# A change to a kernel

A Trainium2 kernel in raw Bass. Each change is traced through the code before it is run; then its result is given, and at the end why.

## The inputs

From the reference program:

~~~python
D_MODEL = 1024
BATCH = 1
SEQ = 512
DEPTH = 1
CHUNK = 64
QBLOCK = 128
PEER_BLOCK = 128
D_MIX = D_MODEL
SSD_WIDTH = D_MIX // 2
SSD_HEAD_DIM = 64
SSD_HEADS = SSD_WIDTH // SSD_HEAD_DIM
SSD_GROUPS = 2
SSD_HPG = SSD_HEADS // SSD_GROUPS
SSD_STATE = 128
SSD_CONV = 4
SSD_CONV_CH = SSD_WIDTH + 2 * SSD_GROUPS * SSD_STATE
DIFF_WIDTH = D_MIX - SSD_WIDTH
DIFF_HEAD_DIM = 64
DIFF_HEADS = DIFF_WIDTH // (2 * DIFF_HEAD_DIM)
ROPE_THETA = 10000.0
IN_WIDTH = SSD_WIDTH + SSD_CONV_CH + SSD_HEADS + 3 * DIFF_WIDTH
PEER_HEADS = 8
PEER_NKEYS = 128
PEER_EXPERTS = PEER_NKEYS * PEER_NKEYS
PEER_TOPK = 16
PEER_QDIM = 256
PEER_HALF = PEER_QDIM // 2
PLE_DIM = 256
EPS = 1e-6
kernel_name = "hybrid_ssd_diffattn_peer_block"
~~~

The reference program's inputs, by name, type and shape:

~~~text
x: float32 [1, 512, 1024]
p: float32 [1, 1, 512, 256]
positions: int32 [1, 512]
norm_mix_g: float32 [1, 1024]
w_in: float32 [1, 1024, 3080]
conv_w: float32 [1, 4, 1024]
conv_b: float32 [1, 1024]
dt_bias: float32 [1, 8]
a_log: float32 [1, 8]
d_skip: float32 [1, 8]
ssd_norm_g: float32 [1, 512]
q_norm_g: float32 [1, 64]
k_norm_g: float32 [1, 64]
lam_vecs: float32 [1, 4, 64]
diff_norm_g: float32 [1, 128]
w_out: float32 [1, 1024, 1024]
norm_ffn_g: float32 [1, 1024]
peer_wq: float32 [1, 1024, 2048]
peer_k1: float32 [1, 128, 128]
peer_k2: float32 [1, 128, 128]
peer_u: float32 [1, 16384, 1024]
peer_v: float32 [1, 16384, 1024]
ple_proj: float32 [1, 256, 1024]
ple_norm_g: float32 [1, 1024]
ple_gate_norm_g: float32 [1, 1024]
ple_gate_w: float32 [1, 1024, 1024]
~~~

## The kernel

This version passes the check below. Parts that the changes do not touch are left out, as marked.

~~~python
import collections
import functools
import math
from contextlib import ExitStack
import numpy as np
import concourse.bass as bass
from concourse import mybir
F32 = mybir.dt.float32
F32R = mybir.dt.float32r
I32 = mybir.dt.int32
BF16 = mybir.dt.bfloat16
U32 = mybir.dt.uint32
ALU = mybir.AluOpType
ACT = mybir.ActivationFunctionType
AX = mybir.AxisListType
P = 128
T = 512
D = 1024
# ... lines 19 to 21 left out
SSD_H, SSD_G, SSD_N, SSD_W = 8, 2, 128, 512
# ... lines 23 to 27 left out
PH, NK, TOPK = 8, 128, 16
LISTS = 2 * PH
PAIRS = PH * TOPK
CAND = sum(TOPK // (i + 1) for i in range(TOPK))
# ... lines 32 to 34 left out
CAND_FIRST = sum(ni * nj for _, ni, _, nj in BLOCKS[:4])
assert CAND_FIRST == sum(FIRST // (i + 1) for i in range(FIRST)) and CAND == sum(ni * nj for _, ni, _, nj in BLOCKS)
# ... lines 37 to 48 left out
K_ID, K_TRI, K_NEG, K_IOTA, K_URO, K_NRO, K_INV = 0, 128, 256, 384, 512, 640, 704
K_END = 736
R_DTB, R_ALOG, R_DSK, R_QG, R_KG, R_LAM, R_DG, R_SG = 0, 8, 16, 24, 88, 152, 408, 536
R_END = 1048
C_MIX, C_FFN, C_GATE, C_CW, C_CB = 0, 8, 16, 24, 56
C_END = 64
UR = 4
U_FIRST = 4
H_AT = 6
# ... lines 58 to 71 stand in the diff
XK = PAIRS // XG
DS = DT - XT
E_AT, Z_AT, Z_EARLY = 8, 12, 2
DOT_AT = (3, 4, 5, 6, 8, 9, 10, 11, 12, 13)
def reached(eng, sem, value):
    if not (isinstance(value, int) and value <= 0):
        eng.wait_ge(sem, value)
class Line:
    def __init__(self, eng, sem):
        self.eng, self.sem, self.count, self.last = eng, sem, {}, None
    def did(self, ins, sem=None):
        sem = sem or self.sem
        n = self.count[id(sem)] = self.count.get(id(sem), 0) + 1
        ins.then_inc(sem, 1)
        self.last = (sem, n)
    def settle(self):
        self.eng.wait_ge(*self.last)
def col(ap, i):
    return ap[:, i:i + 1]
def spread_last(ap, n):
    return ap.unsqueeze(len(ap.shape)).to_broadcast([*ap.shape, n])
# ... lines 93 to 101 left out
class Weights:
    WIDTH = 256
    PIECE = 2
    def __init__(self, sb, new_sem, tag, count, raw=None, hi=None, lo=None, first_in_pieces=False):
        self.count, self.pieces = count, DC // self.PIECE if first_in_pieces else 1
        ring = lambda name, dtype: [t[:, 1 - i, :, :] for t in [sb(f"{tag}_w_{name}", [P, 2, DC, self.WIDTH], dtype)] for i in range(2)]
# ... lines 108 to 136 left out
    def cut_one(self, pool, n):
# ... lines 138 to 143 left out
        pool.tensor_tensor(self.lo[s], self.raw[s], self.hi[s].bitcast(F32), ALU.subtract).then_inc(self.lo_ready[s], 1)
# ... lines 145 to 180 left out
        last = pe.matmul(out, left(0, d), right(1, d), start=False, stop=(d == DC - 1))
# ... lines 182 to 188 left out
    for half in range(2):
# ... lines 190 to 289 left out
        last = pe.matmul(out, lo[:, d * P:(d + 1) * P], dense(hn_hi, d), start=False, stop=(d == DC - 1))
    return last
class Banks:
    def __init__(self, psum, tiles, sems, done, skip=0):
        self.psum, self.sems, self.done, self.skip = psum, sems, done, skip
        self.index, self.place, self.before = {}, {}, {}
        turn, last = collections.Counter(), {}
        for n, (name, ready, value, ring) in enumerate(tiles):
# ... lines 298 to 301 left out
    def end(self, *name):
        return self.done, self.index[name] + 1 - self.skip
    def at(self, *name):
# ... lines 305 to 313 left out
def mixer_and_retrieval(nc, shared, io, h_dram, e_dram, hx_dram):
    h = shared["h"]
    con, cols = shared["con"], shared["cols"]
    hn_hi, hn_lo, hn_at = (shared[k] for k in ("hn_hi", "hn_lo", "hn_at"))
# ... lines 318 to 325 left out
    with ExitStack() as ctx:
        sb = lambda n, s, d=F32: ctx.enter_context(nc.sbuf_tensor(n, s, d))
# ... lines 328 to 339 left out
        psum = shared["psum"]
        bank = Banks(psum, mixer_tiles(), sem, sem["pe_tile"])
# ... lines 342 to 350 left out
        weights.last_products([bank.end(name, half * TB + TB - 1) for name in "qkv" for half in range(2)]
                              + [bank.end("xbc", 2 * n + 1) for n in range(XBC_C // 2)] + [bank.end("e", 2 * TB - 1)]
                              + [bank.end("z", half * TB + TB - 1) for half in range(2)]
                              + [(sem["attn_summed"], TB), bank.end("h", TB - 1)]
                              + [(sem["attn_summed"], 2 * TB), bank.end("h", 2 * TB - 1)]
# ... lines 356 to 369 left out
        at = lambda n, s, kb, d=F32: nc.alloc_sbuf_tensor_at(n, s, d, offset=hn_at + kb * KB)
# ... lines 371 to 428 left out
        def _(sp):
# ... lines 430 to 474 left out
            sp.dma_start(hx_dram, xn(TB - 1)[P - XT:P, :]).then_inc(sem["late_stored"], 16)
            sp.wait_ge(sem["late_stored"], 16)
        @block.gpsimd
        def _(pool):
# ... lines 479 to 483 left out
            pool.tensor_tensor(wdt_lo[:, :, :], wdt[:, :, :], wdt_hi[:, :, :].bitcast(F32), ALU.subtract).then_inc(sem["wdt_lo_ready"], 1)
# ... lines 485 to 488 left out
            for s in range(U_FIRST):
                pool.wait_ge(hi_ready[s], 1)
                pool.tensor_tensor(u_lo[:, s, :], u_raw[:, s, :], u_hi[:, s, :].bitcast(F32), ALU.subtract).then_inc(lo_ready[s], 1)
        @block.tensor
        def _(pe):
            def tile_done(ins):
                ins.then_inc(sem["pe_tile"], 1)
# ... lines 496 to 534 left out
            def score_unit(i):
                b, hh = units[i]
                kend = (b + 1) * P
                pair = [bank.take(pe, "s", i, c) for c in range(2)]
# ... lines 539 to 709 left out
        def _(act):
# ... lines 711 to 713 left out
            for t in range(TB):
                act.wait_ge(x_loaded[t], 16)
                me.did(act.activation(mix[:, t, :], x_in[:, t, :], ACT.Square, accum_out=col(ss, t)), sem["sumsq_ready"])
                me.settle()
                me.did(act.activation(col(root, t), col(ss, t), ACT.Sqrt, scale=1.0 / D, bias=eps), sem["root_ready"])
            act.wait_ge(sem["cols_loaded"], 16)
            for c in range(DC):
                src = bank.filled(act, "xT", c)
                me.did(act.activation(nT_hi[:, c, :], src, ACT.Copy, scale=col(cols, C_MIX + c)), sem["high_ready"])
            act.wait_ge(sem["sine_asked"], 1)
            me.did(act.activation(ang[:, 3, :, :], ang[:, 0, :, :], ACT.Sin, scale=0.5), sem["sine_ready"])
            me.did(act.activation(ang[:, 4, :, :], ang[:, 0, :, :], ACT.Sin), sem["sine_ready"])
            for i in range(4 * TB):
# ... lines 727 to 731 left out
                me.did(act.activation(qks[:, 1, i, :], qks[:, 2, i, :], ACT.Sqrt, scale=1.0 / HD, bias=eps), sem["qkroot_ready"])
            me.did(act.copy(dtT, bank.filled(act, "dtT", 0)[0:SSD_H, :]), sem["dtT_ready"])
# ... lines 734 to 737 left out
            for i in range(2 * TB):
                src = bank.filled(act, "v", i)[:, 0:256]
                half, t = i // TB, i % TB
                me.did(act.copy(v[:, t, half * 256:(half + 1) * 256], src), sem["v_ready"])
                if i == TB - 1:
                    act.wait_ge(sem["abs_ready"], 1)
                    me.did(act.activation(dts[:, X_B, :, :], dts[:, X_A, :, :], ACT.Exp, scale=-1.0), sem["edt_ready"])
            for i in range(2 * DIFF_H):
                src = bank.filled(act, "qkT", i)
                if i < DIFF_H:
                    me.did(act.activation(qkT[:, i, :], src, ACT.Copy, scale=HD ** -0.5), sem["qkT_ready"])
                else:
                    me.did(act.copy(qkT[:, i, :], src), sem["qkT_ready"])
            for c in range(PC):
                me.did(act.copy(pT_hi[:, c, :], bank.filled(act, "pT", c)), sem["pThi_ready"])
            def take_layer_input(j):
                src = bank.filled(act, "e", j)
                me.did(act.copy(e[:, j // 2, (j % 2) * 512:(j % 2) * 512 + 512], src), sem["e_ready"])
# ... lines 756 to 758 left out
            for i in range(len(units) + 2):
# ... lines 760 to 771 left out
                if Z_AT < i <= Z_AT + TB:
                    t = i - Z_AT - 1
                    me.did(act.copy(zs[:, t, 0:256], bank.filled(act, "z", t)[:, 0:256]), sem["z_copied"])
# ... lines 775 to 781 left out
                if 0 <= i - 2:
                    b, hh = units[i - 2]
                    src = bank.filled(act, "o", i - 2)
                    me.did(act.activation(qn[:, b, 0, hh * P:(hh + 1) * P], src[:, 0:P], ACT.Copy, scale=red[:, (i - 2) % 8, 6:7]), sem["o_ready"])
                    if i - 2:
                        act.wait_ge(sem["o_squared"], i - 2)
                    me.did(act.activation(ropeA[:, 0, 0:P], src[:, 0:P], ACT.Square, scale=red[:, (i - 2) % 8, 6:7],
                                          accum_out=col(ssq, 8 + i - 2)), sem["o_squared"])
# ... lines 790 to 792 left out
            me.did(act.activation(rootq[:, 8:24], ssq[:, 8:24], ACT.Sqrt, scale=1.0 / (P * OUT_SCALE ** 2), bias=eps_out), sem["fin_root"])
# ... lines 794 to 801 left out
            for c in range(DC // 2):
                me.did(act.copy(yd[0][:, c, :], bank.filled(act, "yTd", c)), sem["high_ready"])
            act.wait_ge(sem["e_stored"], 16 * TB)
            def decays(t):
                src = bank.filled(act, "xsT", t)
                me.did(act.copy(xs[:, t, :], src), sem["xs_ready"])
                src = bank.filled(act, "bc", t)
                me.did(act.copy(btok[:, t, :], src[:, 0:SSD_G * SSD_N]), sem["btok_ready"])
                me.did(act.activation(dts[:, X_NCS, t, :], src[:, 256:256 + SSD_H], ACT.Copy, scale=-1.0), sem["ncs_ready"])
# ... lines 811 to 824 left out
            def square_scan(t):
# ... lines 826 to 828 left out
                for g in range(SSD_G):
                    gs = slice(g * 256, (g + 1) * 256)
                    me.did(act.activation(ropeB[:, t % 2, gs], mix[:, t, gs], ACT.Square, accum_out=col(ssq, 2 * t + g)), sem["ssd_sums"])
            decays(0)
            decays(1)
            for t in range(Z_EARLY, TB):
                me.did(act.copy(zs[:, t, 256:512], bank.filled(act, "z", TB + t)[:, 0:256]), sem["z_copied"])
# ... lines 836 to 841 left out
            for t in range(1, TB):
                square_scan(t)
                if t >= TB - 2:
                    a, b = (0, TB - 1) if t == TB - 2 else (TB - 1, TB)
                    act.wait_ge(sem["ssd_sums"], 2 * b)
                    me.did(act.activation(rootq[:, 2 * a:2 * b], ssq[:, 2 * a:2 * b], ACT.Sqrt, scale=SSD_G / SSD_W, bias=eps), sem["ssd_root"])
            for c in range(DC // 2):
                me.did(act.copy(nT_hi[:, c, :], bank.filled(act, "yTs", c)), sem["high_ready"])
            act.wait_ge(sem["e_sums"], 1)
            me.did(act.activation(rootq[:, 24:28], rstdq[:, 24:28], ACT.Sqrt, scale=1.0 / D, bias=eps), sem["e_root"])
            for i in range(2 * TB):
# ... lines 853 to 856 left out
                if half:
                    act.wait_ge(sem["hsum_ready"], t + 1)
                    me.did(act.activation(hst[:, 2, t:t + 1], hst[:, 0, t:t + 1], ACT.Sqrt, scale=1.0 / D, bias=eps), sem["hroot_ready"])
            for c in range(DC):
                src = bank.filled(act, "hnT", c)
                me.did(act.activation(hn_hi[:, c, :], src, ACT.Copy, scale=col(cols, C_FFN + c)), sem["hhigh_ready"])
            weights.unused(act, N_Q - 1)
            def round_rows(s):
                act.wait_ge(tile_loaded[s], 16)
                act.copy(u_hi[:, s, :], u_raw[:, s, :]).then_inc(hi_ready[s], 1)
            for f in range(LISTS):
                src = bank.filled(act, "pq", f)
                me.did(act.copy(qx[:, f, :], src), sem["qT_ready"])
# ... lines 870 to 874 left out
            for s in range(2):
                act.wait_ge(tile_used[s], 1)
                act.activation(acts[:, s, 0:DS], psum[:, s, 0:DS], ACT.Gelu).then_inc(act_ready[s], 1)
        @block.vector
        def _(dve):
# ... lines 880 to 885 left out
            for t in range(TB):
# ... lines 887 to 889 left out
                me.did(dve.tensor_scalar(mix[:, t, :], x_in[:, t, :], col(rstd, t), None, ALU.mult), sem["xn_ready"])
# ... lines 891 to 917 left out
            for j in range(2):
                a0 = R_LAM + 128 * j
                me.did(dve.tensor_tensor_reduce(ropeA[:, 0, 64 * j:64 * j + 64], rows[:, a0:a0 + 64], rows[:, a0 + 64:a0 + 128], 1.0, 0.0,
                                                ALU.mult, ALU.add, col(lam, j)), None if j == 0 else sem["lam_asked"])
            me.settle()
            for i in range(4 * TB):
# ... lines 924 to 926 left out
                me.did(dve.tensor_reduce(qks[:, 2, i, :], sqj[:, 0:256].rearrange("p (h d) -> p h d", d=HD), AX.X, ALU.add), sem["qksum_ready"])
# ... lines 928 to 939 left out
                step(dve.tensor_tensor(qn[:, t, w, half * 256:(half + 1) * 256].rearrange("p (h d) -> p h d", d=HD),
                                       ra.rearrange("p (h d) -> p h d", d=HD), spread_last(qks[:, 3, i, :], HD), ALU.mult), sem["qk_ready"])
            DT = lambda i: dts[:, i, :, :]
# ... lines 943 to 946 left out
            step(dve.tensor_tensor(DT(X_DT), src[:, 0:32].rearrange("p (t n) -> p t n", t=TB), bias, ALU.add), sem["dtraw_done"])
            step(dve.scalar_tensor_tensor(DT(X_A), DT(X_DT), -1.0, DT(X_DT), ALU.mult, ALU.max), sem["abs_ready"])
# ... lines 949 to 965 left out
            for c in range(PC):
                dve.wait_ge(sem["pThi_ready"], c + 1)
                me.did(dve.tensor_tensor(pT_lo[:, c, :], bank.at("pT", c), pT_hi[:, c, :].bitcast(F32), ALU.subtract), sem["pT_ready"])
# ... lines 969 to 976 left out
            def find_maxima(i):
# ... lines 978 to 983 left out
                for c in range(2):
                    me.did(dve.tensor_reduce(red[:, i % 8, c:c + 1], bank.at("s", i, c)[:, 0:kend], AX.X, ALU.max, negate=True), sem["bias_ready"])
# ... lines 986 to 1010 left out
            for c in range(DC // 2):
                dve.wait_ge(sem["high_ready"], DC + c + 1)
                me.did(dve.tensor_tensor(yd[1][:, c, :], bank.at("yTd", c), yd[0][:, c, :].bitcast(F32), ALU.subtract), sem["nT_ready"])
            h8 = lambda ap: ap.rearrange("p (h d) -> p h d", d=HD)
            def prepare(t):
# ... lines 1016 to 1018 left out
                step(dve.tensor_tensor(h8(xdt[t % 2]), h8(xs[:, t, :]), spread_last(dts[:, X_DT, t, :], HD), ALU.mult), sem["xdt_ready"])
# ... lines 1020 to 1023 left out
                for g in range(SSD_G):
                    me.did(dve.tensor_tensor(Mt[t % 2][:, g * HPG:(g + 1) * HPG, :], decs[t % 2][:, g, :, :],
                                             cb[:, g * P:(g + 1) * P].unsqueeze(1).to_broadcast([P, HPG, P]), ALU.mult), sem["m_ready"])
# ... lines 1027 to 1065 left out
            for c in range(DC // 2):
                dve.wait_ge(sem["high_ready"], DC + DC // 2 + c + 1)
                me.did(dve.tensor_tensor(nT_lo[:, c, :], bank.at("yTs", c), nT_hi[:, c, :].bitcast(F32), ALU.subtract), sem["nT_ready"])
            dve.wait_ge(sem["e_ready"], 4 * TB)
            me.did(dve.tensor_reduce(rstdq[:, 24:28], ssq[:, 24:32].rearrange("p (t a) -> p t a", a=2), AX.X, ALU.add), sem["e_sums"])
# ... lines 1071 to 1073 left out
            for half in range(2):
                for t in range(TB):
# ... lines 1076 to 1078 left out
                    if half:
                        dve.wait_ge(sem["hsq_ready"], TB + t + 1)
                        me.did(dve.tensor_reduce(hst[:, 0, t:t + 1], hsq[:, t, 0:2], AX.X, ALU.add), sem["hsum_ready"])
# ... lines 1082 to 1085 left out
            for c in range(DC):
                dve.wait_ge(sem["hhigh_ready"], c + 1)
                me.did(dve.scalar_tensor_tensor(hn_lo[:, c, :], bank.at("hnT", c), col(cols, C_FFN + c), hn_hi[:, c, :].bitcast(F32),
                                                ALU.mult, ALU.subtract), sem["hn_ready"])
# ... lines 1090 to 1108 left out
                    me.did(dve.max_index(besti[:, t, f, 8:16], best[:, t, f, 8:16], s_cur[:, t, :]))
            me.settle()
    new_sem.free()
def experts_and_embedding(nc, new_sem, shared, io, act_dram, gate_dram, h_dram, e_dram, hx_dram, xi_dram, xa_dram, out):
    con, hn_hi, hn_lo, scores, h = (shared[k] for k in ("con", "hn_hi", "hn_lo", "scores", "h"))
    best, besti = shared["best"], shared["besti"]
    hn_row = h[:, TB - 1, :]
    OPS = 3 + 2 * len(BLOCKS) + 5 * PH + 2 + 6 + 4
# ... lines 1117 to 1123 stand in the diff
        S = lambda n: new_sem("s_" + n)
        ring = lambda n, k: [S(f"{n}{i}") for i in range(k)]
# ... lines 1126 to 1136 stand in the diff
        in_loaded, wg_ready, whi_ready, wlo_ready = (ring(n, 2) for n in ("in_loaded", "wg_ready", "whi_ready", "wlo_ready"))
        vrow_loaded, vrow_added = ring("vrow_loaded", UR), ring("vrow_added", UR)
# ... lines 1139 to 1148 stand in the diff
        sb("s_tiles", [P, 3 * UR * D])
        raw, hi, lo = (shared[k] for k in ("raw", "hi", "lo"))
        assert raw_at == shared["ring_at"]
        more_at = nc.sbuf_base
        more_row = sb("s_more_row", [P, 1, D])
        acts = shared["acts"]
        assert nc.sbuf_base == shared["ring_at"] + 3 * UR * D * 4 + D * 4
        sb("s_acts", [P, UR, DT])
        w_at = nc.sbuf_base
        w_hi = sb("s_whi", [P, 2, UR, DT], F32R)
        w_lo = sb("s_wlo", [P, 2, UR, DT], F32R)
        late_rows = nc.alloc_sbuf_tensor_at("s_late_rows", [P, U_RING - TB, D], F32, offset=w_at + UR * DT * 4)
        hn_x = nc.alloc_sbuf_tensor_at("s_hn_x", [P, D], F32, offset=w_at)
        x_ids = nc.alloc_sbuf_tensor_at("s_x_ids", [P, PAIRS], U32, offset=w_at + D * 4)
        rows = [h[:, s, :] for s in range(TB - 1)] + [more_row[:, 0, :]] + [late_rows[:, s, :] for s in range(U_RING - TB)]
        gtile_at = nc.sbuf_base
        gtile = sb("s_gtile", [P, 2, NK, GT])
        work = gtile[:, :, :, :].rearrange("p a i t -> p a (i t)")
        match = [work[:, 0, 0:PH * FIRST * n].rearrange("p (h k c) -> p h k c", h=PH, k=FIRST) for n in (CAND_FIRST, CAND)]
        after_match = work[:, 0, PH * FIRST * CAND:]
        top = after_match[:, 0:PAIRS].rearrange("p (h k) -> p h k", h=PH)
        idi = after_match[:, 2 * PAIRS:4 * PAIRS].rearrange("p (j n) -> p j n", j=2).bitcast(I32)
        expert = psum[:, 2, 3 * PAIRS:4 * PAIRS].bitcast(I32)
        cut = {}
        bestf = work[:, 1, 0:LISTS * TOPK].rearrange("p (l k) -> p l k", l=LISTS)
        for name, bank, at_col, n in (("left", 2, 0, PAIRS), ("leftf", 2, PAIRS, PAIRS), ("cand0", 3, 0, PH * CAND),
# ... lines 1175 to 1189 stand in the diff
        hold = sb("s_hold", [P, 1])
        u_row = sb("s_u_row", [P, PAIRS], U32)
        v_row = sb("s_v_row", [P, PAIRS], U32)
        w0 = sb("s_w0", [P, PAIRS])
        dots = sb("s_dots", [P, PAIRS])
        x_row = sb("s_x_row", [P, XK], U32)
        x_dots = sb("s_x_dots", [P, XK])
        x_acts = sb("s_x_acts", [P, XT])
        in_a = sum(DOTS_T) + DOTS_FREE
        x_from = in_a + DOTS_M
        x_till = x_from + XK
        row_of = lambda q: (x_row, q - x_from) if x_from <= q < x_till else (u_row, q if q < x_from else q - XK)
        pos = sb("s_pos", [P, PH, TOPK], U32)
        found = sb("s_found", [P, TB, 3, PAIRS])
        zsum = sb("s_zsum", [P, 2, TB * PH])
        hn_at, scores_at = shared["hn_at"], shared["hn_at"] + 32 * KB
        at = lambda name, shape, offset, dtype=F32: nc.alloc_sbuf_tensor_at(name, shape, dtype, offset=offset)
        W = [P, DC, Weights.WIDTH]
        e = at("e_e", [P, TB, D], hn_at)
        g_weights = Weights(
            sb, new_sem, "e", 4,
            raw=[at(f"e_w_raw{i}", W, hn_at + (16 + 8 * i) * KB)[:, :, :] for i in range(2)],
            hi=[at("e_w_hi0", W, gtile_at + 16 * KB, F32R)[:, :, :], at("e_w_hi1", W, scores_at, F32R)[:, :, :]],
            lo=[at("e_w_lo0", W, gtile_at + 24 * KB, F32R)[:, :, :], at("e_w_lo1", W, scores_at + 8 * KB, F32R)[:, :, :]])
        gain = at("e_gain", [P, D], more_at)
        junk = at("e_junk", [P, D], scores_at + 16 * KB)
# ... lines 1216 to 1230 left out
        bank = Banks(psum, tiles, sem, sem["pe_tile"], skip=8)
        g_weights.last_products([(sem["half_summed"], TB), bank.end("g", TB - 1), (sem["half_summed"], 2 * TB), bank.end("g", 2 * TB - 1)])
        v_rows = io["v_t"].rearrange("i p d -> (i p) d")
        ident, iota = con[:, K_ID:K_ID + P], con[:, K_IOTA:K_IOTA + P]
        block = ctx.enter_context(nc.Block())
        @block.sync
        def _(sp):
# ... lines 1238 to 1240 left out
            def load_value(g, s):
                sp.wait_ge(lo_ready[s], g + turns)
# ... lines 1243 to 1246 left out
            def load_weights(g, par, used):
                reached(sp, wlo_ready[par], used)
                sp.dma_start(a_in[:, par, :, :], act_dram[bass.ds(g * UR, UR)].rearrange("i p t -> p i t")).then_inc(in_loaded[par], 16)
                sp.dma_start(g_in[:, par, :, :, :], gate_dram[:, :, bass.ds(g * UR, UR), :].rearrange("g p i t -> p g i t")).then_inc(in_loaded[par], 16)
            def load_scores(it, s):
                sp.wait_ge(lo_ready[s], it)
                sp.dma_start(raw[:, s, :], io["u_t"][it * UR + s]).then_inc(tile_loaded[s], 16)
                store_acts(it * UR + (s - UR), s, it)
            for g in range(XG):
                sp.dma_start(hn_x[g * XT:(g + 1) * XT, :], hx_dram).then_inc(hx_loaded, 16)
            sp.wait_ge(ones_set, 1)
            with sp.Fori(1, turns - 1) as it:
# ... lines 1259 to 1272 stand in the diff
                    for k in range(UR):
                        sp.wait_ge(act_stored[k], 16 * 2)
                    load_weights(1, 1, 0)
                store_acts(n_steps - UR + s, s, turns)
            for s in range(UR):
                sp.wait_ge(act_stored[s], 16 * turns)
            load_values(1)
            def load_groups(i):
# ... lines 1281 to 1284 left out
            with sp.Fori(1, H_AT) as i:
# ... lines 1286 to 1291 left out
            with sp.Fori(H_AT + TB - 1, turns // 2) as i:
                load_groups(i)
            g_weights.load(sp, 0, io["w_gate"][0])
            for k in range(UR):
                sp.wait_ge(vrow_loaded[k], 16 * turns)
            g_weights.load(sp, 1, io["w_gate"][1])
            for k in range(UR):
                sp.wait_ge(vrow_added[k], turns)
# ... lines 1300 to 1303 left out
            for i, (half, t, c0, c1) in enumerate(parts):
                cs = slice(half * 512 + c0, half * 512 + c1)
# ... lines 1306 to 1309 left out
        def _(pool):
            pair_no = 0
            def low_part(n):
                s, it = n % UR, n // UR
                pool.wait_ge(hi_ready[s], it + 1)
                reached(pool, tile_used[s], it)
                pool.tensor_tensor(lo[:, s, :], raw[:, s, :], hi[:, s, :].bitcast(F32), ALU.subtract).then_inc(lo_ready[s], 1)
            def gather():
                nonlocal pair_no
                q, s = pair_no, pair_no % U_RING
                if q == 0:
                    pool.wait_ge(rows_known, 2)
                if q == x_from:
                    pool.wait_ge(x_loaded, 16)
                ids, c = row_of(q)
                reached(pool, dotted[s], q // U_RING)
                pool.indirect_dma_start(rows[s], None, io["u_rows"], bass.IndirectOffsetOnAxis(ap=ids[:, c:c + 1], axis=0),
# ... lines 1327 to 1337 stand in the diff
                while pair_no < due(n):
                    gather()
            assert pair_no == PAIRS + XK
            def gather_values(n):
                k, g = n % UR, n // UR
                reached(pool, vrow_added[k], g)
                pool.indirect_dma_start(vrows[:, k, :], None, v_rows, bass.IndirectOffsetOnAxis(ap=v_row[:, n:n + 1], axis=0),
# ... lines 1345 to 1347 left out
            pool.wait_ge(tile_used[UR - 1], turns)
# ... lines 1349 to 1354 left out
            for par in range(2):
                pool.wait_ge(wg_ready[par], turns)
            g_weights.cut_one(pool, 0)
            for par in range(2):
                pool.wait_ge(wlo_ready[par], turns // 2)
# ... lines 1360 to 1362 left out
        def _(pe):
            def score(it, s):
                pe.wait_ge(hi_ready[s], it + 1)
                reached(pe, act_ready[(s + 2) % UR], it + (1 if s >= 2 else 0))
                score_products(pe, psU[:, s % 2, 0:DS], hi[:, s, :], lo[:, s, :], (hn_hi, hn_lo), (lo_ready[s], it + 1)).then_inc(tile_used[s], 1)
            for s in range(2, UR):
                score(0, s)
            with pe.Fori(1, TURN_AT // UR) as it:
                for s in range(UR):
                    score(it, s)
            for n in range(TURN_AT, TURN_AT + 2):
                score(n // UR, n % UR)
            pe.wait_ge(found_ready, 1)
            for j in range(3):
                for t in range(1, TB):
                    last = pe.transpose(turned[j][:, (t - 1) * P:t * P], found[:, t, j, :], ident)
# ... lines 1379 to 1398 stand in the diff
            def sum_values(g, par, turn, first=False, final=False):
                def add(o, s, ww, vv, start=False, stop=False):
                    t, half = o // 2, o % 2
                    return pe.matmul(outs[o], ww[:, par, s, t * P:(t + 1) * P], vv[:, s, half * 512:(half + 1) * 512], start=start, stop=stop)
                if first:
                    pe.wait_ge(whi_ready[par], turn)
                    pe.wait_ge(hi_ready[0], g + (turns + 1))
                    for o in range(OUTS):
                        add(o, 0, w_hi, hi, start=True)
                    pe.wait_ge(lo_ready[0], g + (turns + 1))
                    for o in range(OUTS):
                        add(o, 0, w_hi, lo)
                    pe.wait_ge(wlo_ready[par], turn)
# ... lines 1412 to 1414 left out
                else:
                    pe.wait_ge(wlo_ready[par], turn)
                for s in range(first, UR):
                    pe.wait_ge(lo_ready[s], g + (turns + 1))
                    for o in range(OUTS):
                        add(o, s, w_hi, hi)
                        add(o, s, w_hi, lo)
                        last = add(o, s, w_lo, hi, stop=(final and s == UR - 1))
                        if final and s == UR - 1:
                            last.then_inc(sem["out_done"], 1)
# ... lines 1425 to 1431 stand in the diff
            sum_values(1, 1, 1)
            with pe.Fori(1, turns // 2 - 1) as i:
                sum_values(2 * i, 0, i + 1)
                sum_values(2 * i + 1, 1, i + 1)
            sum_values(turns - 2, 0, turns // 2)
            sum_values(turns - 1, 1, turns // 2, final=True)
            turn_blocks(pe, bank, "nT", h_added, 2, lambda t, c: h[:, t, c * P:(c + 1) * P], ident)
            for n in range(4):
# ... lines 1440 to 1442 left out
                for t in range(TB):
                    sums = bank.at("g", half * TB + t) if later else bank.take(pe, "g", half * TB + t)
                    last = product(pe, sums, lambda part, d: nT[part][:, d, t * P:(t + 1) * P],
                                   lambda part, d: w[part][:, d % (DC // 2), :],
# ... lines 1447 to 1450 left out
        def _(act):
            def split(it, s):
                act.wait_ge(tile_loaded[s], 16 * it + 16)
                reached(act, tile_used[s], it)
                reached(act, lo_ready[s], it)
                act.copy(hi[:, s, :], raw[:, s, :]).then_inc(hi_ready[s], 1)
            def gelu(it, s):
                act.wait_ge(tile_used[s], it + 1)
                reached(act, act_stored[s], 16 * it)
                act.activation(acts[:, s, 0:DS], psU[:, s % 2, 0:DS], ACT.Gelu).then_inc(act_ready[s], 1)
            for s in range(UR):
                if s >= 2:
                    split((s + 2) // UR, (s + 2) % UR)
                    gelu(0, s)
            with act.Fori(1, EXP_AT // UR) as it:
                for s in range(UR):
                    split(it + (s + 2) // UR, (s + 2) % UR)
                    gelu(it, s)
            for n in range(EXP_AT, LOOP_A):
                if n == EXP_AT + 3:
                    act.wait_ge(dve_line, TB * OPS)
                    act.activation(found[:, :, 2, :], found[:, :, 2, :], ACT.Exp).then_inc(exp_ready, 1)
                    act.wait_ge(x_known, 1)
                    act.dma_start(xi_dram.rearrange("(g t) k -> t g k", g=XG), x_ids[P - XT:P, :].rearrange("t (g k) -> t g k", g=XG)).then_inc(x_stored, 16)
                if n == EXP_AT + 5:
                    act.wait_ge(x_stored, 16)
# ... lines 1477 to 1498 stand in the diff
                act.wait_ge(dotted[s], x_till // U_RING + (s < x_till % U_RING))
            act.activation(x_dots[:, :], x_dots[:, :], ACT.Gelu).then_inc(x_gelu, 1)
            act.wait_ge(x_gelu, 1)
            act.dma_start(xa_dram, x_dots[:, :]).then_inc(xa_stored, 16)
            steps(2)
            act.wait_ge(xa_stored, 16)
# ... lines 1505 to 1513 stand in the diff
                    gelu(it, s)
            def high_weights(par, turn, used):
                reached(act, tile_used[UR - 1], used)
                act.wait_ge(wg_ready[par], 2 * turn)
                act.copy(w_hi[:, par, :, :], a_in[:, par, :, :]).then_inc(whi_ready[par], 1)
            def high_values(g, par, turn, final=False):
                split(g + turns, 2)
                split(g + turns, 3)
                if not final:
                    high_weights(par, turn, g + turns)
                    split(g + (turns + 1), 0)
                    split(g + (turns + 1), 1)
            for s in range(UR):
                split(turns - 1 + (s + 2) // UR, (s + 2) % UR)
                if s == UR - 1:
                    high_weights(0, 1, 0)
                gelu(turns - 1, s)
# ... lines 1531 to 1533 left out
            with act.Fori(1, turns // 2) as i:
                high_values(2 * i - 1, 0, i + 1)
                high_values(2 * i, 1, i + 1)
            high_values(turns - 1, 0, 0, final=True)
# ... lines 1538 to 1545 left out
            for c in range(DC):
                src = bank.filled(act, "nT", c)
                act.activation(nT_hi[:, c, :], src, ACT.Copy, scale=col(cols, C_GATE + c)).then_inc(sem["high_ready"], 1)
# ... lines 1549 to 1553 left out
            for half, t, c0, c1 in parts:
                src = bank.filled(act, "g", half * TB + t)
                act.activation(gate[:, half * TB + t, c0:c1], src[:, c0:c1], ACT.Sigmoid, scale=st[:, 3, t, 0:1]).then_inc(sem["gate_ready"], 1)
        @block.vector
        def _(dve):
# ... lines 1559 to 1562 left out
            dve.memset(acts[:, :, DS:DT], 1.0).then_inc(ones_set, 1)
# ... lines 1564 to 1572 left out
            def retrieve(t, first_dot, n_dots):
# ... lines 1574 to 1587 left out
                for out, src, rows_of in ((cand[0], b4, left), (cid, i4, leftf)):
                    at = 0
# ... lines 1590 to 1629 left out
                assert me.count[id(dve_line)] == (t + 1) * OPS, me.count[id(dve_line)]
                assert n_waits > max(DOT_AT)
# ... lines 1632 to 1635 left out
            for t in range(1, TB):
                retrieve(t, sum(DOTS_T[:t]), DOTS_T[t])
            dve.tensor_copy(x_ids[:, :], expert).then_inc(x_known, 1)
            for q in range(sum(DOTS_T), in_a):
                dot_of_pair(q)
            done = TB * OPS
            def step(ins):
                nonlocal done
                ins.then_inc(dve_line, 1)
                done += 1
                dve.wait_ge(dve_line, done)
            for q in range(in_a, in_a + DOTS_EXP):
                dot_of_pair(q)
            dve.wait_ge(exp_ready, 1)
            e3 = found[:, :, 2, :].rearrange("p t (h k) -> p t h k", h=PH)
            z2 = zsum[:, :, :].rearrange("p a (t h) -> p a t h", t=TB)
            step(dve.tensor_reduce(z2[:, 0, :, :], e3, AX.X, ALU.add))
            step(dve.reciprocal(zsum[:, 1, :], zsum[:, 0, :]))
            dve.tensor_tensor(e3, e3, spread_last(z2[:, 1, :, :], TOPK), ALU.mult).then_inc(found_ready, 1)
# ... lines 1655 to 1686 stand in the diff
                kept, others = by_group(a_in[:, par, :, sent:DT]), by_group(a_in[:, par, :, 0:sent])
                dve.tensor_tensor(kept, kept, gtile[:, :, bass.ds(g * UR, UR), :].rearrange("p g i t -> p i g t"), ALU.mult).then_inc(wg_ready[par], 1)
                dve.tensor_tensor(others, others, g_in[:, par, :, :, :].rearrange("p g i t -> p i g t"), ALU.mult).then_inc(wg_ready[par], 1)
            def low_weights(par, turn):
                dve.wait_ge(whi_ready[par], turn)
                dve.tensor_tensor(w_lo[:, par, :, :], a_in[:, par, :, :], w_hi[:, par, :, :].bitcast(F32), ALU.subtract).then_inc(wlo_ready[par], 1)
            last = PAIRS + XK
            for c in range(c0, last):
# ... lines 1695 to 1703 left out
            def add_row(g, k):
# ... lines 1705 to 1707 left out
                else:
                    reached(dve, vrow_added[UR - 1], g)
# ... lines 1710 to 1714 left out
            def low_values(g):
                dve.wait_ge(hi_ready[UR - 1], g + (turns + 1))
                dve.wait_ge(tile_used[UR - 1], g + turns)
                dve.tensor_tensor(lo[:, UR - 1, :], raw[:, UR - 1, :], hi[:, UR - 1, :].bitcast(F32), ALU.subtract).then_inc(lo_ready[UR - 1], 1)
# ... lines 1719 to 1743 left out
            dve.wait_ge(vrow_added[UR - 1], turns)
# ... lines 1745 to 1755 left out
            for c in range(DC):
                dve.wait_ge(sem["high_ready"], c + 1)
                me.did(dve.scalar_tensor_tensor(nT_lo[:, c, :], bank.at("nT", c), col(cols, C_GATE + c), nT_hi[:, c, :].bitcast(F32),
                                                ALU.mult, ALU.subtract), sem["nT_ready"])
# ... lines 1760 to 1773 left out
def block_kernel(nc, io, out):
    act_dram = nc.dram_tensor("act_scratch", [NK, P, DT], F32, kind="Internal").ap()
    gate_dram = nc.dram_tensor("gate_scratch", [DT // GT - KEPT, P, NK, GT], F32, kind="Internal").ap()
# ... lines 1777 to 1781 left out
    with ExitStack() as ctx:
        sb = lambda c, n, s, d=F32: c.enter_context(nc.sbuf_tensor(n, s, d))
        shared = {"h": sb(ctx, "h", [P, TB, D]), "con": sb(ctx, "con", [P, K_END]), "cols": sb(ctx, "cols", [P, C_END]),
# ... lines 1785 to 1792 left out
        shared["psum"] = ctx.enter_context(nc.psum_tensor("psum", [P, 8, 512], F32))
# ... lines 1794 to 1818 left out
def kernel(**inputs):
# ... lines 1820 to 1824 left out
    z0, x0, t0, q0 = 0, SSD_W, SSD_W + 1024, SSD_W + 1024 + SSD_H
    cut = [w_in[:, q0:q0 + 512], w_in[:, q0 + 512:q0 + 1024], w_in[:, q0 + 1024:q0 + 1536], w_in[:, x0:x0 + 1024], w_in[:, z0:z0 + 512]]
# ... lines 1827 to 1855 left out
~~~

## The check

Each version is built for the chip and then run in the instruction-level simulator with its race detector on. The run must end, and the outputs must be finite and agree with the reference within bounds. A version can fail by a data race, a semaphore race, a deadlock, NaN or inf, wrong values, a read of memory that it has not written, or a refusal by the build. The simulator fills memory that was never written with NaN and refuses most reads of bytes that still belong to an earlier tile.

## Change 1, to the kernel above

~~~diff
--- before.py
+++ after.py
@@ -58,14 +58,14 @@
 GT = 32
 KB = 1024
 STEP_TOK = 8
-LOOP_A = 72
-EXP_AT, TURN_AT = 64, 68
+LOOP_A, LOOP_STEPS, LOOP_TILES = 40, 24, 40
+EXP_AT, TURN_AT = 32, 36
 FIRST_GATHER = 10
 KEPT = 2
 DT = T - P
 U_RING, U_AHEAD = 8, 4
-DOTS_T, DOTS_M, DOTS_J = (0, 8, 10, 10), 12, 12
-DOTS_FREE = 32
+DOTS_T, DOTS_M, DOTS_J = (0, 8, 10, 10), 12, 50
+DOTS_FREE = 2
 DOTS_EXP, DOTS_PRE = 4, 9
 XT = 16
 XG = P // XT
@@ -1117,7 +1117,10 @@
     n_steps = NK
     turns = n_steps // UR
     n_body = DT // (8 * STEP_TOK)
-    LOOP_C = LOOP_A + 8 * n_body
+    n_spread = DT // STEP_TOK
+    n_loops = n_spread // LOOP_STEPS
+    LOOP_C = LOOP_A + LOOP_TILES * n_loops
+    SPREAD_TILES = [(LOOP_TILES * k // LOOP_STEPS, LOOP_TILES * (k + 1) // LOOP_STEPS) for k in range(LOOP_STEPS)]
     OUTS = 2 * (TB - 1)
     with ExitStack() as ctx:
         sb = lambda n, s, d=F32: ctx.enter_context(nc.sbuf_tensor(n, s, d))
@@ -1126,11 +1129,12 @@
         tile_loaded, hi_ready, lo_ready, tile_used, act_ready = (
             shared[k] for k in ("tile_loaded", "hi_ready", "lo_ready", "tile_used", "act_ready"))
         act_stored = ring("act_stored", UR)
-        spread_ready, gates_summed, gates_copied = (ring(n, 2) for n in ("spread_ready", "gates_summed", "gates_copied"))
+        spread_ready, gates_summed, gates_added = (ring(n, 2) for n in ("spread_ready", "gates_summed", "gates_added"))
         gates_stored = ring("gates_stored", 2)
         row_loaded, dotted = ring("row_loaded", U_RING), ring("dotted", U_RING)
         rows_known, dots_ready, w0_gelu = S("rows_known"), S("dots_ready"), S("w0_gelu")
         dve_line, hn_copied = S("dve_line"), S("hn_copied")
+        hot_ready = S("hot_ready")
         ones_set, hx_loaded, x_known, x_stored, x_loaded = (S(n) for n in ("ones_set", "hx_loaded", "x_known", "x_stored", "x_loaded"))
         x_gelu, xa_stored, xa_back, x_weighted = (S(n) for n in ("x_gelu", "xa_stored", "xa_back", "x_weighted"))
         exp_ready, found_ready, all_turned, ids_ready = (S(n) for n in ("exp_ready", "found_ready", "all_turned", "ids_ready"))
@@ -1139,10 +1143,9 @@
         h0_loaded, h_loaded, h_added = S("h0_loaded"), S("h_loaded"), S("h_added")
         psum = shared["psum"]
         psU = psum[:, 0:2, 0:DT]
-        psG = psum[:, 2:4, :].rearrange("p a (n k) -> p a n k", k=P)
+        psG = [psum[:, b:b + 2, :].rearrange("p b (n a k) -> p (b n) a k", a=2, k=P) for b in (2, 6)]
         hn_dot = psum[:, 4:6, :].rearrange("p a n -> p (a n)")
         turned = [psum[:, bank, 0:DT] for bank in (2, 6, 3)]
-        iota_ps = psum[:, 6, DT:512]
         outs = [psum[:, o, :] for o in (2, 3, 6, 7, 0, 1)]
         raw_at = nc.sbuf_base
         lo_at = raw_at + 2 * UR * D * 4
@@ -1175,15 +1178,17 @@
                                       ("cand1", 6, 0, PH * CAND), ("cid", 7, 0, PH * CAND), ("posf", 2, 2 * PAIRS, PAIRS)):
             cut[name] = psum[:, bank, at_col:at_col + n]
         assert PH * FIRST * CAND + 4 * PAIRS <= NK * GT
-        assert PAIRS * 4 <= 512 and PH * CAND <= 512 and P <= 512 - DT
+        assert PAIRS * 4 <= 512 and PH * CAND <= 512
         cand = [cut[f"cand{a}"].rearrange("p (h c) -> p h c", h=PH) for a in range(2)]
         cid = cut["cid"].rearrange("p (h c) -> p h c", h=PH)
         posf, left, leftf = (cut[n].rearrange("p (h k) -> p h k", h=PH) for n in ("posf", "left", "leftf"))
         vrows = nc.alloc_sbuf_tensor_at("s_vrows", [P, UR, D], F32, offset=shared["hn_at"])
         flat = scores[:, :, :, :].rearrange("p t l k -> p (t l k)")
-        n_hot = 4 * STEP_TOK * P
-        onehot = flat[:, 0:n_hot].rearrange("p (a b n k) -> p a b n k", a=2, b=2, k=P)
-        pair = flat[:, n_hot:n_hot + 2 * DT].rearrange("p (j t) -> p j t", j=2)
+        flat_at = shared["hn_at"] + 32 * KB
+        hot = nc.alloc_sbuf_tensor_at("s_hot", [P, 2, STEP_TOK, 3, P], F32R, offset=flat_at)
+        gates = nc.alloc_sbuf_tensor_at("s_gates", [P, 2, DT], F32R, offset=flat_at + 24 * KB)
+        pair_ids = nc.alloc_sbuf_tensor_at("s_pair_ids", [P, 2, DT], F32, offset=flat_at + 27 * KB)
+        x_gates = sb("s_x_gates", [P, XT])
         a_in = flat[:, 0:2 * UR * DT].rearrange("p (a i t) -> p a i t", a=2, i=UR)
         sent = DT - KEPT * GT
         g_in = flat[:, 2 * UR * DT:2 * UR * (DT + sent)].rearrange("p (a g i t) -> p a g i t", a=2, i=UR, t=GT)
@@ -1259,14 +1264,13 @@
                 for s in range(UR):
                     load_scores(it, s)
             load_scores(turns - 1, 0)
-            load_scores(turns - 1, 1)
             for tile in range(2):
                 sp.wait_ge(gates_stored[tile], 16 * (n_body - 1))
             for s in range(UR):
                 sp.wait_ge(act_stored[s], 16)
             load_weights(0, 0, 0)
-            load_scores(turns - 1, 2)
-            load_scores(turns - 1, 3)
+            for s in range(1, UR):
+                load_scores(turns - 1, s)
             for s in range(UR):
                 load_value(0, s)
                 if s == 1:
@@ -1327,11 +1331,7 @@
                                         bounds_check=NK * NK - 1).then_inc(row_loaded[s], 16)
                 pair_no += 1
             def due(n):
-                if n < EXP_AT:
-                    return max(0, min(2 * (n - FIRST_GATHER + 1), in_a * (n - FIRST_GATHER + 1 + U_AHEAD) // (EXP_AT - FIRST_GATHER), in_a))
-                if n < LOOP_A:
-                    return in_a + 3 + 11 * (n - EXP_AT) // 8
-                return min(PAIRS + XK, in_a + DOTS_PRE + 3 * (n - LOOP_A + 3) // 2)
+                return max(0, min(PAIRS + XK, 2 * (n - FIRST_GATHER + 1), 5 * (n - FIRST_GATHER + 1) // 4 + 5))
             for n in range(n_steps):
                 if n >= U_FIRST:
                     low_part(n)
@@ -1379,20 +1379,21 @@
             last.then_inc(all_turned, 1)
             for n in range(TURN_AT + 2, LOOP_A):
                 score(n // UR, n % UR)
-            def spread_and_score(j):
-                for k in range(8):
+            def score_and_spread(j):
+                for k in range(LOOP_STEPS):
+                    for m in range(*SPREAD_TILES[k]):
+                        score((LOOP_TILES // UR) * j + (LOOP_A + m) // UR, m % UR)
                     par = k % 2
-                    pe.wait_ge(spread_ready[par], 4 * j + k // 2 + 1)
+                    pe.wait_ge(spread_ready[par], (LOOP_STEPS // 2) * j + k // 2 + 1)
                     for half in range(2):
-                        reached(pe, gates_copied[half], 8 * j + k)
+                        reached(pe, gates_added[half], LOOP_STEPS * j + k)
                         for n in range(4):
-                            last = pe.matmul(psG[:, half, n, :], onehot[:, par, 0, 4 * half + n, :], onehot[:, par, 1, 4 * half + n, :],
+                            last = pe.matmul(psG[half][:, n, :, :], hot[:, par, 4 * half + n, 0, :], hot[:, par, 4 * half + n, 1:3, :],
                                              start=True, stop=True)
                         last.then_inc(gates_summed[half], 1)
-                    score(2 * j + (LOOP_A // UR + k // UR), k % UR)
-            spread_and_score(0)
-            with pe.Fori(1, n_body) as j:
-                spread_and_score(j)
+            score_and_spread(0)
+            with pe.Fori(1, n_loops) as j:
+                score_and_spread(j)
             with pe.Fori(LOOP_C // UR, turns) as it:
                 for s in range(UR):
                     score(it, s)
@@ -1425,7 +1426,7 @@
                     if not (final and s == UR - 1):
                         last.then_inc(tile_used[s], 1)
             for half in range(2):
-                pe.wait_ge(gates_copied[half], 8 * n_body)
+                pe.wait_ge(gates_added[half], n_spread)
             for s in range(UR - 2, UR):
                 pe.wait_ge(act_ready[s], turns)
             sum_values(0, 0, 1, first=True)
@@ -1477,22 +1478,33 @@
                     act.dma_start(x_row[:, :], xi_dram).then_inc(x_loaded, 16)
                 split((n + 2) // UR, (n + 2) % UR)
                 gelu(n // UR, n % UR)
-            def steps(j, also=None, keep=False):
-                for k in range(8):
-                    tile = k // 4
-                    split(2 * j + (LOOP_A // UR + (k + 2) // UR), (k + 2) % UR)
-                    if k % 4 == 0:
-                        reached(act, gates_stored[tile], 16 * j)
-                    for half in range(2):
-                        act.wait_ge(gates_summed[half], 8 * j + k + 1)
-                        t0 = (k % 4) * STEP_TOK + half * 4
-                        act.copy(gtile[:, tile, :, t0:t0 + 4].rearrange("p i t -> p t i"), psG[:, half, :, :]).then_inc(gates_copied[half], 1)
-                    gelu(2 * j + (LOOP_A // UR + k // UR), k % UR)
+            def weigh_hot(step, part):
+                if part == 0:
+                    act.wait_ge(hot_ready, step + 1)
+                for n in range(STEP_TOK):
+                    ins = act.activation(hot[:, step % 2, n, 1 + part, :], hot[:, step % 2, n, 2, :].bitcast(F32), ACT.Copy,
+                                         scale=col(gates[:, part, :].bitcast(F32), step * STEP_TOK + n))
+                if part == 1:
+                    ins.then_inc(spread_ready[step % 2], 1)
+            def steps(j, also=None):
+                for own in range(8 * j, 8 * j + 8):
+                    loop, k, tile, step = own // LOOP_STEPS, own % LOOP_STEPS, own // 4 % 2, own + 1
+                    first, end = SPREAD_TILES[k]
+                    for m in range(first, end):
+                        at = LOOP_A + LOOP_TILES * loop + m
+                        split((at + 2) // UR, (at + 2) % UR)
+                        if m == first and step < n_spread:
+                            weigh_hot(step, 0)
+                        gelu(at // UR, at % UR)
+                        if m == first and step < n_spread:
+                            weigh_hot(step, 1)
                     if also:
-                        also(k)
-                    if k % 4 == 3 and not keep:
-                        act.wait_ge(gates_copied[1], 8 * j + k + 1)
-                        act.dma_start(gate_dram[2 * j + tile], gtile[:, tile, :, :]).then_inc(gates_stored[tile], 16)
+                        also(own % 8)
+                    if own % 4 == 1 and 4 < own < n_spread - 8 * (KEPT // 2) + 4:
+                        act.wait_ge(gates_added[1], own - 1)
+                        act.dma_start(gate_dram[own // 4 - 1], gtile[:, 1 - tile, :, :]).then_inc(gates_stored[1 - tile], 16)
+            weigh_hot(0, 0)
+            weigh_hot(0, 1)
             steps(0)
             steps(1)
             for s in range(U_RING):
@@ -1505,9 +1517,9 @@
             def take_back(g):
                 act.dma_start(x_acts[g * XK:(g + 1) * XK, :], xa_dram[g * XT:(g + 1) * XT, :].rearrange("t k -> k t"), allow_slow_non_contiguous=True).then_inc(xa_back, 16)
             steps(3, also=take_back)
-            with act.Fori(4, n_body - 1) as j:
+            for j in range(4, n_body - 1):
                 steps(j)
-            steps(n_body - 1, keep=True)
+            steps(n_body - 1)
             with act.Fori(LOOP_C // UR, turns - 1) as it:
                 for s in range(UR):
                     split(it + (s + 2) // UR, (s + 2) % UR)
@@ -1655,32 +1667,46 @@
             for q in range(in_a + DOTS_EXP, in_a + DOTS_PRE):
                 dot_of_pair(q)
             dve.wait_ge(all_turned, 1)
-            dve.tensor_copy(pair[:, 0, :], turned[0]).then_inc(ids_ready, 1)
-            dve.tensor_copy(pair[:, 1, :], turned[2]).then_inc(ids_ready, 1)
-            dve.tensor_copy(iota_ps, iota).then_inc(ids_ready, 1)
-            dve.wait_ge(ids_ready, 3)
-            iota3 = iota.unsqueeze(1).to_broadcast([P, STEP_TOK, P])
+            for j in range(2):
+                dve.tensor_copy(pair_ids[:, j, :], turned[j]).then_inc(ids_ready, 1)
+            dve.tensor_copy(x_gates[:, :], turned[2][:, DS:DT]).then_inc(ids_ready, 1)
+            dve.tensor_copy(gates[:, 0, :], turned[2]).then_inc(ids_ready, 1)
+            dve.wait_ge(ids_ready, 4)
+            dve.tensor_tensor(gates[:, 1, :], turned[2], gates[:, 0, :].bitcast(F32), ALU.subtract).then_inc(ids_ready, 1)
+            dve.wait_ge(ids_ready, 5)
+            def add_gates(step):
+                j, tile, t0 = step // 8, step % 8 // 4, step % 4 * STEP_TOK
+                if step % 4 == 0:
+                    reached(dve, gates_stored[tile], 16 * j)
+                for half in range(2):
+                    dve.wait_ge(gates_summed[half], step + 1)
+                    dve.tensor_reduce(gtile[:, tile, :, t0 + 4 * half:t0 + 4 * half + 4].rearrange("p i t -> p t i"),
+                                      psG[half].rearrange("p n a k -> p n k a"), AX.X, ALU.add).then_inc(gates_added[half], 1)
             c0 = in_a + DOTS_PRE
             c = c0
-            for step_no in range(8 * n_body):
+            for step_no in range(n_spread):
+                if step_no >= 2:
+                    add_gates(step_no - 2)
                 if step_no == DS // STEP_TOK:
                     dve.wait_ge(xa_back, 16 * XG)
-                    dve.tensor_tensor(pair[:, 1, DS:DT], pair[:, 1, DS:DT], x_acts[:, :], ALU.mult).then_inc(x_weighted, 1)
+                    dve.tensor_tensor(x_gates[:, :], x_gates[:, :], x_acts[:, :], ALU.mult).then_inc(x_weighted, 1)
                     dve.wait_ge(x_weighted, 1)
-                par, t0 = step_no % 2, step_no * STEP_TOK
-                reached(dve, gates_summed[1], step_no - 1)
-                for n in range(STEP_TOK):
-                    dve.tensor_scalar(onehot[:, par, 0, n, :], iota_ps, col(pair[:, 0, :], t0 + n), col(pair[:, 1, :], t0 + n),
-                                      ALU.is_equal, ALU.mult)
-                dve.tensor_tensor(onehot[:, par, 1, :, :], iota3, spread_last(turned[1][:, t0:t0 + STEP_TOK], P), ALU.is_equal)\
-                    .then_inc(spread_ready[par], 1)
-                for _ in range(3 if step_no == 1 else 2 - par if step_no else 0):
+                    dve.tensor_copy(gates[:, 0, DS:DT], x_gates[:, :]).then_inc(x_weighted, 1)
+                    dve.wait_ge(x_weighted, 2)
+                    dve.tensor_tensor(gates[:, 1, DS:DT], x_gates[:, :], gates[:, 0, DS:DT].bitcast(F32), ALU.subtract).then_inc(x_weighted, 1)
+                    dve.wait_ge(x_weighted, 3)
+                par, toks = step_no % 2, slice(step_no * STEP_TOK, (step_no + 1) * STEP_TOK)
+                dve.tensor_tensor(hot[:, par, :, 0:3:2, :], iota.unsqueeze(1).unsqueeze(1).to_broadcast([P, STEP_TOK, 2, P]),
+                                  spread_last(pair_ids[:, :, toks].rearrange("p j n -> p n j"), P), ALU.is_equal).then_inc(hot_ready, 1)
+                for _ in range(DOTS_J * (step_no + 1) // LOOP_STEPS - DOTS_J * step_no // LOOP_STEPS):
                     dot_of_pair(c)
                     c += 1
-            c0 += DOTS_J * n_body
+            for step_no in range(n_spread - 2, n_spread):
+                add_gates(step_no)
+            c0 += DOTS_J * n_loops
             assert c == c0
             for half in range(2):
-                dve.wait_ge(gates_copied[half], 8 * n_body)
+                dve.wait_ge(gates_added[half], n_spread)
             def weights(g, par, turn):
                 dve.wait_ge(in_loaded[par], 32 * turn)
                 by_group = lambda ap: ap.rearrange("p i (g t) -> p i g t", t=GT)
~~~

### Trace

1. Hunks in order.
- Constants: LOOP_A 72→40, EXP_AT 32, TURN_AT 36, DOTS_J 50, DOTS_FREE 2.
- Derived: n_spread, n_loops, SPREAD_TILES, LOOP_C.
- Semaphores: `gates_copied` becomes `gates_added`; `hot_ready` is new.
- PSUM: `psG` becomes two views, banks 2-3 and 6-7; `iota_ps` goes.
- SBUF: `hot`, `gates`, `pair_ids` alias the scores area; `x_gates` adds 64 B.
- SP: three last score loads move behind `load_weights(0, 0, 0)`.
- Pool: `due`. PE: `score_and_spread`. ACT: `weigh_hot` and `steps`. DVE: `add_gates`, one compare per step, a split of the gates.

2. Constants. DT=384, so n_spread=48, n_loops=2, n_body=6, LOOP_C=40+80=120. PE runs tiles 0-35, then 36-37, turns, 38-39, 40-119 in the loops, then `pe.Fori(30, 32)`. ACT runs 32-39 singly, 40-119 in `steps`, then from 120. SPREAD_TILES is (0,1),(1,3),(3,5),(5,6)…(38,40); every range is nonempty, so `m == first` fires once per step. After tile 39 ACT has split 41; `steps` splits at+2=42 first and 121 last, and the loop at it=30 continues with 122. No gap.

3. Space. `hot` is 2·8·3·128·4 = 24576 B, `gates` 3072, `pair_ids` 3072: 30720 of the 32768 B of scores (4·16·128·4). `flat_at` equals `scores_at`. The earlier scores reader in this phase is DVE retrieval, whose line completes before these writes. The 64 B of `x_gates` is negligible.

4. Operand legality. The compare writes `hot[:, par, :, 0:3:2, :]`: free dims 8, 2, 128 with steps 384, 256, 1; the inputs broadcast to the same shape. That is three free dims, as the printed `kept` product also has. The reduce input is (4,128,2) with steps 256, 1, 128, since the bank step 512 merges with n. The output is F32 in SBUF. Each matmul writes 256 columns inside one bank, with `start=True, stop=True`; a later start in that bank clears bits, not data, by the Trainium skill's PSUM page, and nothing accumulates across them. The matmul operands are F32R, written as F32R by DVE or ACT.

5. Arithmetic. Slot 0 is the one-hot of turned[0], slot 2 of turned[1]. ACT part 0 writes slot 1 = slot 2 × high gate, then part 1 overwrites slot 2 with slot 2 × low gate. Is slot 2 spoiled too soon? Likely not: part 0 comes first on the same engine, though no wait or drain covers its read before part 1's overwrite. The product gives partition = left id, k = right id, and the reduce over a adds the two parts. The old roles of the indices are kept.

6. Reuse of `hot`. DVE at step s rewrites buffer s%2 after `add_gates(s-2)`, which waits `gates_summed[half] >= s-1` for both halves, so PE has finished step s-2. ACT waits `hot_ready >= step + 1`, a single increment per step; PE waits `spread_ready[par]` at 12j+k//2+1: 1,1,2,2,…, and 24 for step 47. The increment sits on the last of eight part-1 activations, all in FIFO order. Closed.

7. Reuse of `psG`. PE waits `gates_added[half] >= 24j+k` before step 24j+k, so the previous reduce of those banks is complete. Banks 2, 3 and 6 also hold `turned`: DVE copies all of it and waits `ids_ready` 4 and 5 before the first `hot_ready`, on which PE depends through ACT. Bank 7's `cid` belongs to retrieval, over before `found_ready`. At the end PE waits for 48 adds per half before using `outs`. No bank collision with psU (0-1) or hn_dot (4-5).

8. `gtile` stores. The condition `own % 4 == 1 and 4 < own < 44` gives own=5,9,…,41: ten stores, indices own//4-1 = 0…9. own=5 has tile 1, stores tile 0 after gates_added[1]≥4; own=41 stores tile 1 after ≥40. Each semaphore gets five increments of 16, matching SP's 80. `add_gates(8)` waits 16 (own=5), `add_gates(40)` and `(44)` wait 80 (own=37, 41). Steps 40-47 stay, which is KEPT=2. Successive stores on one semaphore are separated by these waits.

9. Cycle among ACT, DVE and PE? At ACT own=o, part 0 needs DVE step o+1, which needs add_gates(o-1), thus PE spread o-1, which needs weigh_hot(o-1) (done at own o-2), earlier adds, and tiles of step o-1, whose gelus ACT has passed. The store wait at own=o needs only spread o-2. No cycle.

10. Gathers. in_a=30, x_from=42, x_till=58, c0=39. Exp at tile 35 needs dots 0-27: due(28)=28. DVE's dots to 33 precede exp: due(33)=35, whose last gather, q=34, needs dot 26. Pool's due(39)=42 needs dot 33, before the exp wait. At n=40 due=43: q=42 needs x_loaded, issued by ACT at tile 37, and dot 34, after `found_ready`. PE's wait for found_ready after tile 37 thus cannot hold Pool in a ring.

11. In the loop, at ACT own=o, split reaches tile 42+5o//3, where due is about 46+2.08o; DVE must have dotted about 41+2.08o rows to give hot o+1. There are rows to spare. Ring reuse asks for about 38+2.08o dots, fewer than DVE holds by step o-1. Last: dots 39+100=139 need due(117)=140; due(121) is 144, so `pair_no == PAIRS + XK` holds. `c == c0` holds, since 50·48//24=100.

12. Extra tokens. ACT waits, after own=15, for dots below 58; DVE reaches 59 at step 9. The eight take-backs run at own 24-31; DVE waits 128 at step 46 (368//8). It rewrites gate columns 368-383 with x_weighted waits 1, 2 and 3 before `hot_ready` 47, and ACT reads column 368 only at weigh_hot(46). Ordered.

13. SP: does `load_weights(0, 0, 0)` overwrite live `hot`? It fills bytes 0-6143 and 12288-17407, inside both buffers. gates_stored=80 alone proves PE's spreads only to step 40. `load_scores(turns - 1, 0)` comes earlier, and ends in `store_acts(120, 0, 31)`. The body is left out, but storing tile 120's activations has to follow gelu(120), hence PE score(120), issued after every spread; the TensorE page says matmuls complete in program order. By then weigh_hot(47) is past too. `gates` and `pair_ids` start at 24 KiB, past the 22 KiB of a_in and g_in. The moved loads 125-127 are not needed earlier: ACT splits them after its steps.

14. Leftovers: `n_hot`, `onehot` and `iota_ps` have no printed use remaining. `at` inside `steps` is only a local name.

15. No fault found. The riskiest access is the weight load over `hot`, closed by `store_acts(it * UR + (s - UR), s, it)` in `load_scores(turns - 1, 0)`, whose body is not printed. A pass is expected; the residue is a race there or a build rule on the new patterns.

Verdict before the run: it passes the check (chance of passing: 82 in 100).

### Result

The version passed the check. It also gave the right result on a Trainium2 chip.

## Why change 1 passed

A near version deadlocked:

~~~text
DeadlockException: Deadlock detected!
simulate(): machine quiescent with 33 timeline(s) still parked — deadlock:
  core 0 I-11210: parked on SemWait { wait: SyncWait { sync_type: semaphore, id: 129, ant_name: Some("s_gates_added1"), wait_mode: sem_ge_imm, wait_value: Some(4), wait_reg: None }, receive_overhead_ns: 4 }
  core 0 I-13225: parked on SemWait { wait: SyncWait { sync_type: semaphore, id: 132, ant_name: Some("s_row_loaded0"), wait_mode: sem_ge_imm, wait_value: Some(112), wait_reg: None }, receive_overhead_ns: 7 }
[cut]
~~~

From that version to this one:

~~~diff
--- before.py
+++ after.py
@@ -1332,5 +1332,5 @@
                 pair_no += 1
             def due(n):
-                return min(PAIRS + XK, 5 * (n - FIRST_GATHER + 1) // 4 + 1) if n >= FIRST_GATHER else 0
+                return max(0, min(PAIRS + XK, 2 * (n - FIRST_GATHER + 1), 5 * (n - FIRST_GATHER + 1) // 4 + 5))
             for n in range(n_steps):
                 if n >= U_FIRST:
@@ -1487,5 +1487,5 @@
                 if part == 1:
                     ins.then_inc(spread_ready[step % 2], 1)
-            def steps(j, also=None, keep=False):
+            def steps(j, also=None):
                 for own in range(8 * j, 8 * j + 8):
                     loop, k, tile, step = own // LOOP_STEPS, own % LOOP_STEPS, own // 4 % 2, own + 1
@@ -1501,7 +1501,7 @@
                     if also:
                         also(own % 8)
-                    if own % 4 == 3 and not keep:
-                        act.wait_ge(gates_added[1], own + 1)
-                        act.dma_start(gate_dram[2 * j + tile], gtile[:, tile, :, :]).then_inc(gates_stored[tile], 16)
+                    if own % 4 == 1 and 4 < own < n_spread - 8 * (KEPT // 2) + 4:
+                        act.wait_ge(gates_added[1], own - 1)
+                        act.dma_start(gate_dram[own // 4 - 1], gtile[:, 1 - tile, :, :]).then_inc(gates_stored[1 - tile], 16)
             weigh_hot(0, 0)
             weigh_hot(0, 1)
@@ -1520,5 +1520,5 @@
             for j in range(4, n_body - 1):
                 steps(j)
-            steps(n_body - 1, keep=True)
+            steps(n_body - 1)
             with act.Fori(LOOP_C // UR, turns - 1) as it:
                 for s in range(UR):
~~~

The riskiest link is a ring of ACT, DVE and Pool. Pool's `low_part(n)` waits `hi_ready` from ACT's split before it gathers up to `due(n)`; DVE cannot dot a row before its gather, and ACT's store waits for DVE's adds.

The near version closed that ring. At own=3 ACT had split tile 47 and waited `gates_added[1]` for own+1=4, the first parked wait. The fourth add, `add_gates(3)`, comes at step_no 5, after steps 0-4 have dotted 50·5//24=10 rows, 39 to 48. Row 48 is slot 0's seventh load, 16·7=112, the second parked wait. The old `due(47)` was 5·38//4+1=48, so rows ended at 47; row 48 needed n=48, whose split came after the blocked wait. The message shows the two values but names no engine for them; the code identifies them.

The version here has `due(47)`=52. It also moves the same wait, still 4, to own=5, when tile 51 has been split and `due(51)`=57. By count either change alone opens this ring; not run singly. The deciding rule is from the code: a blocked in-order wait must not need a row whose gather follows a split behind that wait.

The trace in hindsight. The forecast was right. Step 11 decided it: its demand, rows for `hot` o+1, exceeds the store's, and its counts hold. Step 9's "needs only spread o-2" is false: `add_gates(o-2)` also follows the dots of steps up to o-1, so at own=5 rows through 48 are needed. Step 1's "three last score loads move" and step 13's "moved loads 125-127" are false: one load moved, tile 125; 126 and 127 already followed `load_weights(0, 0, 0)`. Step 13 rested on the left-out body of `store_acts`; the pass found no race there in the simulator. Step 15's doubt about a build rule on the new patterns is settled for this build, and the chip run gave the right result.

To carry over. When a change moves a store's wait or a gather schedule in a loop shared by in-order engines, count at each blocking wait the highest row it needs, and compare it with the rows due from the tiles already split there.
